# A change to a kernel

A Trainium2 kernel in raw Bass. Each change is traced through the code before it is run; then its result is given, and at the end why.

## The inputs

From the reference program:

~~~python
D_MODEL = 1024
BATCH = 1
SEQ = 128
DEPTH = 2
DEC_BATCH = 1
DEC_SEQ = 512
PAST_LEN = 128
GRID_W = 64
N_EVEN = (DEPTH + 1) // 2
N_ODD = DEPTH // 2
N_ATTN_LAYERS = N_EVEN
N_MOD = 6
EPS = 1e-6
CONV_WIDTH = 512
CONV_KERNEL = 31
N_HEADS = 8
N_KV_HEADS = 2
HEAD_DIM = 64
ATTN_WIDTH = N_HEADS * HEAD_DIM
KV_WIDTH = N_KV_HEADS * HEAD_DIM
Q_BLOCK = 128
ROPE_THETA = 10000.0
FOURIER_GROUPS = 4
FOURIER_GROUP_DIM = 128
FOURIER_WIDTH = FOURIER_GROUPS * FOURIER_GROUP_DIM
SHORT_WIDTH = 512
SHORT_KERNEL = 3
EVEN_IN = 2 * CONV_WIDTH + ATTN_WIDTH + 2 * KV_WIDTH
EVEN_OUT = CONV_WIDTH + ATTN_WIDTH
ODD_IN = FOURIER_WIDTH + 3 * SHORT_WIDTH
ODD_OUT = FOURIER_WIDTH + SHORT_WIDTH
PEER_HEADS = 8
PEER_KEYS = 128
PEER_EXPERTS = PEER_KEYS * PEER_KEYS
PEER_QDIM = 256
PEER_HALF = PEER_QDIM // 2
PEER_TOPK = 16
PEER_TOKEN_BLOCK = 128
kernel_name = 'hybrid_diffusion_prefix_trunk_step'
~~~

The reference program's inputs, by name, type and shape:

~~~text
x_prompt: float32 [1, 128, 1024]
x_sample: float32 [1, 512, 1024]
cache_k: float32 [1, 1, 128, 2, 64]
cache_v: float32 [1, 1, 128, 2, 64]
c: float32 [1, 1024]
c_ctx: float32 [1024]
w_mod: float32 [2, 1024, 6144]
b_mod: float32 [2, 6144]
norm_mix_g: float32 [2, 1024]
norm_ffn_g: float32 [2, 1024]
w_in_even: float32 [1, 1024, 1792]
w_out_even: float32 [1, 1024, 1024]
conv_dw_w: float32 [1, 31, 512]
conv_dw_b: float32 [1, 512]
conv_ln_g: float32 [1, 512]
conv_ln_b: float32 [1, 512]
q_norm_g: float32 [1, 64]
k_norm_g: float32 [1, 64]
w_in_odd: float32 [1, 1024, 2048]
w_out_odd: float32 [1, 1024, 1024]
short_conv_w: float32 [1, 3, 512]
peer_wq: float32 [2, 1024, 2048]
peer_keys: float32 [2, 8, 2, 128, 128]
peer_u: float32 [2, 16384, 1024]
peer_v: float32 [2, 16384, 1024]
final_norm_g: float32 [1024]
~~~

## The kernel

This version passes the check below. Parts that the changes do not touch are left out, as marked.

~~~python
from contextlib import ExitStack
import numpy as np
import concourse.bass as bass
from concourse import mybir
F32 = mybir.dt.float32
U32 = mybir.dt.uint32
ALU = mybir.AluOpType
ACT = mybir.ActivationFunctionType
AX = mybir.AxisListType.X
P = 128
D = 1024
DC = D // P
# ... lines 13 to 19 left out
NW = 3
NWA = 9
# ... lines 22 to 33 left out
HD = 64
# ... lines 35 to 37 left out
CTX, SMP = 0, 1
BLOCKS = {CTX: [0], SMP: [1, 2, 3, 4]}
PARTS = {(0, CTX): ((0, 1),), (0, SMP): ((0, 1), (1, 2), (2, 4)), (1, CTX): ((0, 1),), (1, SMP): ((0, 1), (1, 4))}
SINGLE = [(l, g, q) for (l, g), parts in PARTS.items() for q, (lo, hi) in enumerate(parts) if hi - lo == 1]
# ... lines 42 to 44 left out
BESIDE_HEAD = ((13, 14), (15, 16), (17, 18), (19, 20), (21, 22), (23,), (), ())
RATES = {(0, SMP): {"norm": 1, "vg": (5, 5, 5, 5), "vg_end": 2, "qkv": 5, "attend": (3, 5, 5, 5), "conv_norm": (4, 4, 4),
                    "out": (1, 1, 2), "norm2": (1, 1, 1), "slice": ((1, 3), (4, 4), 6)},
# ... lines 48 to 53 stand in the diff
CTX_EARLY = 14
ODD_STEPS = (("fT", 0), ("fT", 1), ("cv", 0), ("cv", 1), ("fT", 2), ("fT", 3),
             ("gb", 0), ("gb", 1), ("cv", 2), ("cv", 3), ("gb", 2), ("gb", 3))
# ... lines 57 to 71 left out
def plan_boxes():
    keys = []
    def mix(l, g):
# ... lines 75 to 80 stand in the diff
            keys.append(("modT",))
            keys.append(("cwT", l, g))
        if l == 0:
            for c in range(4):
                keys.append(("vg", g, c))
            if g == SMP:
                keys.append(("ckT", g))
            keys.append(("qkv", g, 0))
            for b in range(nb):
                if b + 1 < nb:
                    keys.append(("qkv", g, b + 1))
                keys.append(("qkT", g, b))
        else:
            for name, c in ODD_STEPS:
                keys.append((name, g, c))
            for b in range(nb):
                keys.append(("Y", g, b))
            for c in range(4):
                keys.append(("ffT", g, c))
        for q, (lo, hi) in enumerate(PARTS[l, g]):
            single = (l, g, q) in SINGLE
            if l == 0:
                for b in range(lo, hi):
                    keys.append(("S", g, b, 0))
                    for h in range(HEADS):
                        if h < HEADS - 1:
                            keys.append(("S", g, b, h + 1))
                        keys.append(("PT", g, b, h))
# ... lines 109 to 127 stand in the diff
                for s in range(4 * half, 4 * half + 4):
                    keys.append(("kyT", l, g, q, s))
                    for name in () if wide else ("q", "sc"):
                        for j in range(2):
                            keys.append((name, l, g, q, 2 * s + j))
                if wide:
                    keys.append(("qsT", l, g, q, half))
                    keys.append(("scs", l, g, q, half))
    keys.append(("condT",))
# ... lines 137 to 140 left out
    plan, uses, box = {}, [0] * BOXES, 0
    for k in keys:
# ... lines 143 to 150 left out
        box = (box + 1) % BOXES
    return plan
def plan_weights():
    order = []
    def mod(part):
        for s in range(HEADS * part, HEADS * part + HEADS):
            order.append((("wmod", 1, s), ("mod", s), 1))
    def last_use(s, g):
        return ("vg", g, 1 if s in (0, 2) else 3) if s < 4 else ("qkv", g, len(BLOCKS[g]) - 1)
    def mix(l, g):
        if (l, g) == (0, CTX):
            for kind, s in FIRST_ORDER:
                order.append((("wmod", 0, s), None, 1) if kind == "wmod" else (("win", 0, CTX, s), last_use(s, CTX), 1))
        elif l == 0:
            for s in (0, 2, 1, 3, 4, 5, 6):
                order.append((("win", l, g, s), last_use(s, g), 1))
        else:
            for s, (name, c) in ODD_SLICES:
                order.append((("win", l, g, s), (name, g, c), 1))
# ... lines 170 to 191 left out
    for entry in order:
        key, last, dmas = entry
# ... lines 194 to 196 left out
        slot = NWA - 1 if n == early - 1 else n % NWA if n < early else (n - early) % NW
# ... lines 198 to 202 left out
def build(nc, T, outs):
# ... lines 204 to 206 left out
    with ExitStack() as ctx:
# ... lines 208 to 213 left out
        modrow = dram("modrow", [2, 2, 6, D])
        sc = dram("sc", [80, P, 2, KEYS])
        ident = sb("ident", [P, P])
        ones = sb("ones", [P, P])
# ... lines 218 to 256 left out
        BC = sb("BC", [P, 3, D])
# ... lines 258 to 291 left out
        def S(*key):
            name = "_".join(str(k) for k in key)
            if name not in named:
                named[name] = sem(name)
            return named[name]
        def wait(eng, s, n):
            if n > 0:
                eng.wait_ge(s, n)
        class Chain:
            def __init__(self, eng, s):
                self.eng, self.s, self.n = eng, s, 0
            def __call__(self, ins):
                self.n += 1
                ins.then_inc(self.s, 1)
                self.eng.wait_ge(self.s, self.n)
        def rate(l, g, name, at=None):
            found = RATES.get((l, g), {}).get(name, ((0, 0),) if name == "slice" else 0)
            return found[at] if isinstance(found, tuple) else found
# ... lines 310 to 315 stand in the diff
            else:
                eng.wait_ge(S("stage_out", l, g, q, h % 2), 16 * (h // 2 + (0 if (l, g) == (0, CTX) else 1)))
        def fill(pe, key):
            box, use = boxes[key]
            if use:
                pe.wait_ge(box_free[box], use)
            return ps_box[box]
        def filled(ins, key):
            ins.then_inc(box_ready[boxes[key][0]], 1)
        def take(eng, key):
            box, use = boxes[key]
            eng.wait_ge(box_ready[box], use + 1)
            return ps_box[box]
        def give(ins, key):
            ins.then_inc(box_free[boxes[key][0]], 1)
# ... lines 331 to 336 stand in the diff
            elif slot < NW:
                home = w_slots[:, slot, 0:DC * WC]
            elif slot < NW + 4:
                home = v_ring[:, 2 * (slot - NW):2 * (slot - NW) + 2, :].rearrange("p n d -> p (n d)")
            else:
                home = seg_bufs[:, 2 * (slot - NW - 4):2 * (slot - NW - 4) + 2, :].rearrange("p n d -> p (n d)")
            return home.rearrange("p (c n) -> p c n", c=DC)
        def weight(pe, key):
            slot, count, _ = weights[key]
            pe.wait_ge(w_landed[slot], count)
            return slot_view(slot)
        def wide_view(slot):
            return slot_view(slot).rearrange("p c n -> p (c n)").rearrange("p (c n) -> p c n", c=2)
# ... lines 350 to 353 left out
        def load_weight(sp, key, src, col, extra=None):
            slot, _, before = weights[key]
            if before is not None and before[1] is None:
                sp.wait_ge(S("wmod_read", before[0][1]), before[0][2] + 1)
            elif before is not None and before[1][0] in ("wout_read", "wq_read"):
                sp.wait_ge(S(before[1][0]), before[1][1])
            elif before is not None:
                box, use = boxes[before[1]]
                sp.wait_ge(box_ready[box], use + 1)
            if key[0] == "wmod":
                sp.dma_start(wide_view(slot), mod_src(key[1], key[2])).then_inc(w_landed[slot], 16)
            elif key[0] == "wq" and key[1:4] + (key[4] // 4,) in WIDE:
                half, a = key[4] // 4, key[4] % 4
                sp.dma_start(wide_view(slot), src.rearrange("(a c p) n -> a p c n", a=4, p=P)[a][:, :, D * half:D * half + D]
                             ).then_inc(w_landed[slot], 16)
            elif key[0] == "wout" and key[1:4] in SINGLE:
                sp.dma_start(wide_view(slot), src.rearrange("(a c p) n -> a p c n", a=4, p=P)[key[4]]).then_inc(w_landed[slot], 16)
            else:
                sp.dma_start(slot_view(slot), src.rearrange("(c p) n -> p c n", p=P)[:, :, col:col + WC]).then_inc(w_landed[slot], 16)
            if extra is not None:
                sp.dma_start(weight_keys(key), extra).then_inc(w_landed[slot], 16)
# ... lines 375 to 480 left out
        def mod_rows_in(eng):
            for part in range(2):
# ... lines 483 to 485 left out
                for j in range(4):
                    eng.dma_start(mod_at(part, "bias")[32 * j:32 * j + 2, :].rearrange("g (m n) -> g m n", n=MC),
                                  bias[j].partition_broadcast(2)).then_inc(S("mod_in", part), 16)
                    eng.dma_start(mod_at(part, "gain")[32 * j:32 * j + 2, :], gain[j].partition_broadcast(2)).then_inc(S("mod_in", part), 16)
        block = ctx.enter_context(nc.Block())
        @block.sync
        def _(sp):
# ... lines 493 to 499 left out
            def row_home(l, m, j, row, at, n):
                sp.dma_start(modrow[l, :, m:m + n].rearrange("g m (j n) -> j g m n", j=4)[j],
# ... lines 502 to 506 left out
            def later_in(part):
                at = HEADS * WC * part
                bias = T["b_mod"][1, at:at + HEADS * WC].rearrange("(m j n) -> j m n", j=4, n=MC)
                for j in range(4):
                    sp.dma_start(t_seg[32 * j:32 * j + 2, 0:2 * MC].rearrange("g (m n) -> g m n", n=MC),
                                 bias[j].partition_broadcast(2)).then_inc(S("later_in"), 16)
                if part != 1:
                    gain = T["norm_ffn_g" if part else "norm_mix_g"][1].rearrange("(j n) -> j n", j=4)
                    for j in range(4):
                        sp.dma_start(later_gain[part][32 * j:32 * j + 2, :], gain[j].partition_broadcast(2)).then_inc(S("later_in"), 16)
# ... lines 517 to 519 left out
            def later_out(part):
                given(sp, ("mod", HEADS * part + HEADS - 1))
                if part != 1:
                    sp.wait_ge(S("later_row"), 1 if part == 0 else 2)
# ... lines 524 to 530 stand in the diff
                    sp.dma_start(sw_raw, T["short_conv_w"][0]).then_inc(S("cw_in", l, g), 16)
            def bc_in(l, g):
                load_bc(l, g, 1, 0, "bc_in")
                load_bc(l, g, 0, 1, "bc_in")
# ... lines 535 to 564 left out
            def gate_in(l, g):
                sp.wait_ge(S("h_tok", l, g), len(BLOCKS[g]))
                load_bc(l, g, 2, 2, "bc_gate")
                load_bc(l, g, 4, 0, "bc_ffn")
                load_bc(l, g, 3, 1, "bc_ffn")
            def out_in(l, g):
                gate_in(l, g)
                wout_in(l, g, 0)
            def prep(l, g, q):
# ... lines 574 to 582 stand in the diff
                box, use = boxes[("qs", 1, SMP, 0, 1)]
                sp.wait_ge(box_ready[box], use + 1)
                sp.dma_start(final_g, T["final_norm_g"].partition_broadcast(P)).then_inc(fg_landed, 16)
# ... lines 586 to 588 left out
            def load_gate(l, g):
                sp.dma_start(g_seg[:, :], modrow[l, g, 5].partition_broadcast(P)).then_inc(seg_landed, 16)
# ... lines 591 to 596 left out
            for n, (kind, s) in enumerate(FIRST_ORDER):
# ... lines 598 to 603 left out
                elif (kind, s) == ("wmod", 7):
                    tables_load()
                elif (kind, s) == ("wmod", 20):
# ... lines 607 to 610 left out
            load_bc(0, CTX, 2, 2, "bc_gate")
# ... lines 612 to 618 left out
            sp.wait_ge(S("mod_out", 0), 192)
            load_bc(0, CTX, 4, 0, "bc_ffn")
            load_bc(0, CTX, 3, 1, "bc_ffn")
# ... lines 622 to 630 stand in the diff
            sp.wait_ge(S("mod_out", 1), 64)
            later_in(1)
            later_weights(1)
# ... lines 634 to 715 left out
        def _(pe):
# ... lines 717 to 776 left out
            def slices(which):
                for s in which:
# ... lines 779 to 783 left out
            def later_slice(s):
                filled(mod_product(fill(pe, ("mod", s))[:, 0:MC], 1, s, True, True), ("mod", s))
            def mod_turn():
                pe.wait_ge(S("mod_taken"), 2)
                pe.wait_ge(S("mod_row"), 1)
                box = fill(pe, ("modT",))
# ... lines 790 to 796 left out
                filled(last, ("modT",))
            def cw_turn(l, g):
                rows = CW_ROWS if l == 0 else 3
                pe.wait_ge(S("cw_in", l, g), 16 * (4 if l == 0 else 1))
                box = fill(pe, ("cwT", l, g))
# ... lines 802 to 804 left out
                filled(last, ("cwT", l, g))
            def turn_h(l, g, name, ready, q=None, part=None):
                for b in range(*(part or ((0, len(BLOCKS[g])) if q is None else PARTS[l, g][q]))):
                    pe.wait_ge(S(ready, l, g), b + 1)
                    box = fill(pe, (name, l, g, b))
                    src = h_tile(b) if name == "hT" else h2_tile(l, g, b)
                    for c in range(DC):
# ... lines 812 to 817 stand in the diff
                return last
            def even_a(g, beside=lambda c: None):
# ... lines 820 to 822 left out
                for c in range(4):
                    wv = weight(pe, ("win", 0, g, c // 2))
                    wg = weight(pe, ("win", 0, g, 2 + c // 2))
                    box = fill(pe, ("vg", g, c))
                    proj_t(box[:, 512:512 + t], wg, (c % 2) * P, h)
                    filled(proj_t(box[:, 0:t], wv, (c % 2) * P, h), ("vg", g, c))
# ... lines 829 to 831 left out
            def even_qkv(g, beside=lambda: None):
                nb = len(BLOCKS[g])
                h = ht(g)
                if g == SMP:
                    pe.wait_ge(S("cache_dup"), 1)
                    box = fill(pe, ("ckT", g))
                    for v in range(2):
                        last = nc.tensor.transpose(box[:, v * P:(v + 1) * P], kdup[:, v * P:(v + 1) * P], ident[:, :])
                    filled(last, ("ckT", g))
                def project(b):
                    box = fill(pe, ("qkv", g, b))
# ... lines 843 to 847 left out
                    filled(last, ("qkv", g, b))
                project(0)
                for b in range(nb):
# ... lines 851 to 855 left out
                    box = fill(pe, ("qkT", g, b))
# ... lines 857 to 860 left out
                    filled(last, ("qkT", g, b))
            def attend(g, b, beside=lambda h: None):
                nk = n_keys(g)
                q, k = q_t(g), k_t(g)
                given(pe, ("qkT", g, len(BLOCKS[g]) - 1))
                def score(h):
                    lo = HD * (h % 2)
                    box = fill(pe, ("S", g, b, h))
                    for at in range(0, nk, 512):
                        to = min(nk, at + 512)
                        last = nc.tensor.matmul(box[:, at:to], q[lo:lo + HD, h // 2, b * P:(b + 1) * P],
                                                k[lo:lo + HD, h // 4, at:to], start=True, stop=True)
                    filled(last, ("S", g, b, h))
                score(0)
                for h in range(HEADS):
                    if h < HEADS - 1:
                        score(h + 1)
                    given(pe, ("S", g, b, h))
                    box = fill(pe, ("PT", g, b, h))
                    for kb in range(nk // P):
                        last = nc.tensor.transpose(box[:, kb * P:(kb + 1) * P], prob[:, kb * P:(kb + 1) * P], ident[:, :])
                    filled(last, ("PT", g, b, h))
                    rows(rate(0, g, "attend", b))
                    given(pe, ("PT", g, b, h))
                    box = fill(pe, ("O", g, b, h))
                    for kb in range(nk // P):
                        last = nc.tensor.matmul(box[:, 0:HD], prob_t[:, kb, :], v_t[:, kb, HD * (h // 4):HD * (h // 4) + HD],
                                                start=(kb == 0), stop=(kb == nk // P - 1))
                    filled(last, ("O", g, b, h))
                    beside(h)
                pe.wait_ge(S("o_unit", g), b + 1)
                box = fill(pe, ("oT", g, b))
                for c in range(4):
                    last = nc.tensor.transpose(box[:, c * P:(c + 1) * P], o_tok[:, c * P:(c + 1) * P], ident[:, :])
                filled(last, ("oT", g, b))
# ... lines 896 to 993 left out
            def scores_wide(l, g, q, half):
# ... lines 995 to 1022 left out
                box = fill(pe, ("scs", l, g, q, half))
                for n in range(8):
                    last = nc.tensor.matmul(box[:, n * P:(n + 1) * P], qs[:, n, :], ky[:, n // 2, n % 2, :], start=True, stop=True)
                filled(last, ("scs", l, g, q, half))
            def scores(l, g, q, first=0, end=8):
                lo, hi = PARTS[l, g][q]
                t = P * (hi - lo)
                given(pe, ("h2T", l, g, hi - 1))
                for s in range(first, end):
                    if (l, g, q, s // 4) in WIDE:
                        if s % 4 == 0:
                            scores_wide(l, g, q, s // 4)
                        continue
                    w = weight(pe, ("wq", l, g, q, s))
                    kr = weight_keys(("wq", l, g, q, s))
                    box = fill(pe, ("kyT", l, g, q, s))
                    for j in range(2):
                        last = nc.tensor.transpose(box[:, j * P:(j + 1) * P], kr[:, j, :], ident[:, :])
                    filled(last, ("kyT", l, g, q, s))
                    for j in range(2):
                        box = fill(pe, ("q", l, g, q, 2 * s + j))
                        filled(proj_t(box[:, 0:t], w, j * P, h2_t(l, g, q)), ("q", l, g, q, 2 * s + j))
                        rows(slice_rate(l, g, q, s // 4) // 2)
                    given(pe, ("kyT", l, g, q, s))
                    for j in range(2):
                        n = 2 * s + j
                        given(pe, ("q", l, g, q, n))
                        box = fill(pe, ("sc", l, g, q, n))
                        for b in range(hi - lo):
                            last = nc.tensor.matmul(box[:, b * P:(b + 1) * P], q_sb(l, g, q, j)[:, b * P:(b + 1) * P],
                                                    ky_sb(l, g, q)[:, j, :], start=True, stop=True)
                        filled(last, ("sc", l, g, q, n))
# ... lines 1055 to 1062 left out
            attend(CTX, 0, lambda h: slices(BESIDE_HEAD[h]))
            conv_norm(CTX, 0)
            mix_out(0, CTX, 0)
# ... lines 1066 to 1077 stand in the diff
            scores(0, SMP, 0)
            attend(SMP, 1, lambda h: later_slice(HEADS + h))
            conv_norm(SMP, 1)
            mix_out(0, SMP, 1)
            turn_h(0, SMP, "h2T", "h2_tok", 1)
            scores(0, SMP, 1)
            attend(SMP, 2, lambda h: later_slice(2 * HEADS + h))
            attend(SMP, 3)
# ... lines 1086 to 1088 left out
            scores(0, SMP, 2)
            rows(ROWS - place[1])
            start(3)
            rows(ROWS)
# ... lines 1093 to 1104 stand in the diff
            rows(TOPK + V_LAG + rate(1, SMP, "early"))
# ... lines 1106 to 1111 stand in the diff
            rows(ROWS - place[1])
            start(6)
            rows(TOPK + V_LAG + 4)
            mix_out(1, SMP, 1)
            turn_h(1, SMP, "h2T", "h2_tok", 1)
            scores(1, SMP, 1)
# ... lines 1118 to 1126 left out
        def _(act):
# ... lines 1128 to 1135 left out
            def spread_weights(i):
                wait(act, w_done, i + 1)
                wait(act, diag_done, GROUPS * i)
                for e in range(4):
                    for q in range(4):
                        dst, src = by_quarter(w_v[:, :], w_tok[:, :], e, q)
                        last = nc.scalar.activation(dst, src, ACT.Copy)
                last.then_inc(w_v_done, 1)
            def spread_indices(i, h):
                wait(act, topk_done, i + 1)
                wait(act, vsum_done, GROUPS * (i - 1))
                for e in range(4):
                    for q in range(4):
                        dst, src = by_quarter(idx_v[:, h % 2, :], idx[:, h % 2, :], e, q)
                        last = nc.scalar.activation(dst, src, ACT.Copy)
# ... lines 1151 to 1160 left out
            def take_h(seg):
# ... lines 1162 to 1165 left out
                nc.scalar.activation(h_cur[:, :], src, ACT.Copy).then_inc(h_ready, 1)
            def seg_square(seg):
                wait(act, x_new, seg + 1)
                chain(nc.scalar.activation(t_seg[:, :], x_home(seg), ACT.Square, accum_out=seg_st[:, 0:1]))
                nc.scalar.activation(seg_st[:, 1:2], seg_st[:, 0:1], ACT.Sqrt, bias=eps[:, 0:1], scale=1.0 / D).then_inc(ss_done, 1)
# ... lines 1171 to 1205 left out
            def odd_rows(g, name, c):
# ... lines 1207 to 1209 left out
                elif (name, c) == ("gb", 1):
                    rows(rate(1, g, "cv_end"))
            def cond():
                give(nc.scalar.activation(cond_t[:, :], take(act, ("condT",))[:, 0:16], ACT.Silu), ("condT",))
            def small_in():
# ... lines 1215 to 1217 left out
                for h in range(10):
                    act.dma_start(gain[:, HD * h:HD * (h + 1)],
                                  T["q_norm_g" if h < 8 else "k_norm_g"][0].partition_broadcast(P)).then_inc(S("gain_in", CTX), 16)
            def cw_sb(l, g):
                rows = CW_ROWS if l == 0 else 3
                box = take(act, ("cwT", l, g))
                dst = cw if l == 0 else cw_odd
# ... lines 1225 to 1230 stand in the diff
                n = rate(l, g, "norm") if q is None else rate(l, g, "norm2", q)
                if q is None and l == 1:
                    act.wait_ge(x_new, hi + g)
                elif q is None:
# ... lines 1235 to 1237 left out
                for b in range(lo, hi):
# ... lines 1239 to 1243 left out
                    nc.scalar.activation(st[:, at + 4 + b:at + 5 + b], st[:, at + b:at + b + 1], ACT.Sqrt, bias=eps[:, 0:1],
                                         scale=1.0 / D).then_inc(S("rms", name, l, g), 1)
# ... lines 1246 to 1250 left out
            def h_sb(l, g, name, b, q):
                if (l, g, name) == (0, CTX, "hT"):
                    homes = (take(act, ("modT",)), h_cur)
                    for n in range(2):
                        last = nc.scalar.activation(mod_t[:, 16 * n:16 * n + 16].rearrange("p (j n) -> p j n", j=2),
                                                    homes[n][:, :].rearrange("p (j n) -> p j n", j=2)[:, :, 0:8], ACT.Copy)
                    give(last, ("modT",))
                    given(act, ("modT",))
                box = take(act, (name, l, g, b))
                if (l, g, name) == (0, CTX, "hT"):
                    for c in range(DC):
                        at = 8 * (c // 2) + 2 * (c % 2)
                        last = nc.scalar.activation(ht(g)[:, c, :], box[:, c * P:(c + 1) * P], ACT.Identity,
                                                    scale=mod_t[:, at + 4:at + 5], bias=mod_t[:, at:at + 1])
                    give(last, (name, l, g, b))
                    return
                dst, at = (ht(g), b * P) if q is None else (h2_t(l, g, q), (b - PARTS[l, g][q][0]) * P)
                give(nc.scalar.activation(dst[:, :, at:at + P], box[:, :].rearrange("p (c t) -> p c t", c=8), ACT.Copy),
                     (name, l, g, b))
            def even_a(g):
                t = tokens(g)
                for c in range(4):
                    box = take(act, ("vg", g, c))
# ... lines 1274 to 1278 left out
            def even_qkv(g):
                off = 1 if g == SMP else 0
                if g == SMP:
                    box = take(act, ("ckT", g))
                    give(nc.scalar.activation(k_t(g)[:, :, 0:P], box[:, 0:256].rearrange("p (v t) -> p v t", v=2), ACT.Copy,
                                              scale=HD ** -0.5), ("ckT", g))
                for b in range(len(BLOCKS[g])):
                    box = take(act, ("qkv", g, b))
                    if b:
                        act.wait_ge(S("rot", g), b)
                    elif g == SMP:
                        act.wait_ge(S("cache_dup"), 1)
                    nc.scalar.activation(raw[:, 0:QK], box[:, 0:QK], ACT.Copy)
                    give(nc.scalar.activation(v_t[:, b + off, :], box[:, QK:QK + P], ACT.Copy), ("qkv", g, b))
                    rows(rate(0, g, "qkv"))
                    act.wait_ge(S("qk_ss", g), b + 1)
                    nc.scalar.activation(st[:, 34:44], st[:, 24:34], ACT.Sqrt, bias=eps[:, 0:1], scale=1.0 / HD).then_inc(S("qk_rms", g), 1)
                    box = take(act, ("qkT", g, b))
                    nc.scalar.activation(q_t(g)[:, :, b * P:(b + 1) * P], box[:, 0:512].rearrange("p (c t) -> p c t", c=4), ACT.Copy)
                    give(nc.scalar.activation(k_t(g)[:, :, (b + off) * P:(b + off + 1) * P],
                                              box[:, 512:768].rearrange("p (v t) -> p v t", v=2), ACT.Copy,
                                              scale=HD ** -0.5), ("qkT", g, b))
            def attend(g, b):
                nk = n_keys(g)
                def take_o(h):
                    give(nc.scalar.activation(o_tok[:, h * HD:(h + 1) * HD], take(act, ("O", g, b, h))[:, 0:HD], ACT.Copy),
                         ("O", g, b, h))
                if b > 1:
                    act.wait_ge(S("o_unit", g), b - 1)
                for h in range(HEADS):
                    n = b * HEADS + h
                    box = take(act, ("S", g, b, h))
                    act.wait_ge(S("row_max", g), n + 1)
                    if n:
                        bx, use = boxes[("PT", g, (n - 1) // 8, (n - 1) % 8)]
                        act.wait_ge(box_ready[bx], use + 1)
                    give(nc.scalar.activation(prob[:, 0:nk], box[:, 0:nk], ACT.Exp, bias=st[:, 44 + n % 2:45 + n % 2],
                                              accum_out=o_sum(b)[:, h:h + 1]), ("S", g, b, h))
                    if h:
                        take_o(h - 1)
                    box = take(act, ("PT", g, b, h))
                    if n:
                        bx, use = boxes[("O", g, (n - 1) // 8, (n - 1) % 8)]
                        act.wait_ge(box_ready[bx], use + 1)
# ... lines 1323 to 1328 stand in the diff
                box = take(act, ("oT", g, b))
                give(nc.scalar.activation(cat(b)[:, 4:8, :], box[:, 0:512].rearrange("p (c t) -> p c t", c=4), ACT.Copy),
                     ("oT", g, b))
            def conv_norm(g, q):
# ... lines 1333 to 1338 left out
                box = take(act, ("var", g, q))
                give(nc.scalar.activation(small(1)[:, 0:t], box[:, 0:t], ACT.Sqrt, bias=eps[:, 0:1]), ("var", g, q))
                rows(rate(0, g, "conv_norm", q) // 2)
                act.wait_ge(S("conv_unit", g), q + 1)
                for c in range(4):
                    nc.scalar.activation(cat_row(c, lo, hi), by_block(out[:, c, :]), ACT.Silu, scale=cw[:, c, CONVK + 1:CONVK + 2],
                                         bias=cw[:, c, CONVK + 2:CONVK + 3]).then_inc(S("cat_a", g), 1)
            def odd_a(g):
                t = tokens(g)
                for name, c in ODD_STEPS:
                    if name == "fT":
                        box = take(act, ("fT", g, c))
                        give(nc.scalar.activation(f_t(g)[:, c, :], box[:, 0:t], ACT.Copy), ("fT", g, c))
                    elif name == "cv":
                        box = take(act, ("cv", g, c))
                        if c:
                            given(act, ("cv", g, c - 1))
                        nc.scalar.activation(gc_sb[:, 0:t], box[:, 0:t], ACT.Copy).then_inc(S("gc", g), 1)
                    odd_rows(g, name, c)
            def odd_fft(g):
                t = tokens(g)
                for b in range(len(BLOCKS[g])):
                    box = take(act, ("Y", g, b))
                    give(nc.scalar.activation(y_tok(g)[:, b].rearrange("p c n -> p (c n)"), box[:, :], ACT.Copy), ("Y", g, b))
                    rows(rate(1, g, "Y"))
                for c in range(4):
                    box = take(act, ("ffT", g, c))
                    give(nc.scalar.activation(cat_row(c, 0, len(BLOCKS[g])), by_block(box[:, 0:t]), ACT.Copy), ("ffT", g, c))
# ... lines 1367 to 1389 left out
            def scores(l, g, q, first=0, end=8):
                lo, hi = PARTS[l, g][q]
                t = P * (hi - lo)
                for s in range(first, end):
                    if (l, g, q, s // 4) in WIDE:
                        if s % 4 == 0:
                            scores_wide(l, g, q, s // 4)
                        continue
                    box = take(act, ("kyT", l, g, q, s))
                    give(nc.scalar.activation(ky_sb(l, g, q), box[:, 0:256].rearrange("p (j k) -> p j k", j=2), ACT.Copy),
                         ("kyT", l, g, q, s))
                    for j in range(2):
                        box = take(act, ("q", l, g, q, 2 * s + j))
                        give(nc.scalar.activation(q_sb(l, g, q, j), box[:, 0:t], ACT.Copy), ("q", l, g, q, 2 * s + j))
                        rows(slice_rate(l, g, q, s // 4) // 2)
                    direct = (l, g) == (0, CTX) and s < 2
                    kept = n_held(l, g, q)
                    for j in range(2):
                        n = 2 * s + j
                        box = take(act, ("sc", l, g, q, n))
                        if kept:
                            last = nc.scalar.activation(held(l)[:, :, s, j, :], box[:, 0:P * kept].rearrange("p (b k) -> p b k", b=kept),
                                                        ACT.Copy)
                        if hi - lo > kept:
                            if j == 0 and s >= (4 if (l, g) == (0, CTX) else 2):
                                stored(act, l, g, q, s - 2)
                            dst = s_buf[:, s, j, :] if direct else stage(l, g, q, s % 2)[:, j, :]
                            last = nc.scalar.activation(dst, box[:, P * kept:t], ACT.Copy)
                        give(last, ("sc", l, g, q, n))
                    given(act, ("sc", l, g, q, 2 * s + 1))
                    if kept:
                        act.sem_inc(S("held", l), 1)
                    if direct:
                        act.sem_inc(s_landed[s], 16)
                    elif hi - lo > kept:
                        act.dma_start(sc[8 * seg_of(l, g, hi - 1) + s].rearrange("p j k -> p (j k)"),
                                      stage(l, g, q, s % 2).rearrange("p j k -> p (j k)")
                                      ).then_inc(S("stage_out", l, g, q, s % 2), 16)
# ... lines 1428 to 1436 left out
            attend(CTX, 0)
            conv_norm(CTX, 0)
            norm(0, CTX, "h2T", 0)
            scores(0, CTX, 0, 0, 4)
            exps(0, 0)
# ... lines 1442 to 1447 stand in the diff
            norm(0, SMP, "hT")
            all_stored(0, CTX, 0)
            even_a(SMP)
            even_qkv(SMP)
            attend(SMP, 0)
# ... lines 1453 to 1455 left out
            scores(0, SMP, 0)
            all_stored(0, SMP, 0)
            attend(SMP, 1)
# ... lines 1459 to 1461 left out
            scores(0, SMP, 1)
            all_stored(0, SMP, 1)
            attend(SMP, 2)
            attend(SMP, 3)
# ... lines 1466 to 1468 left out
            scores(0, SMP, 2)
            all_stored(0, SMP, 2)
            rows(ROWS - place[1])
            start(3)
            rows(ROWS)
# ... lines 1474 to 1486 stand in the diff
            rows(TOPK + V_LAG + rate(1, SMP, "early"))
# ... lines 1488 to 1493 stand in the diff
            all_stored(1, SMP, 0)
            rows(ROWS - place[1])
# ... lines 1496 to 1499 left out
            scores(1, SMP, 1)
# ... lines 1501 to 1510 left out
        def _(dve):
            chain = Chain(dve, dve_chain)
            nc.vector.memset(eps[:, :], EPS)
            nc.vector.memset(ones[:, :], 1.0 / 512).then_inc(S("ones_set"), 1)
# ... lines 1515 to 1617 left out
            def odd_rows(g, name, c):
# ... lines 1619 to 1621 left out
                elif (name, c) == ("gb", 1):
                    rows(rate(1, g, "cv_end"))
            def mod_vector(part, m):
# ... lines 1625 to 1628 left out
                for j in range(4):
                    row = mod_at(part, "row")[32 * j:32 * j + 2, at:at + MC]
                    ins = nc.vector.tensor_tensor(row, src[32 * j:32 * j + 2, :], mod_at(part, "bias")[32 * j:32 * j + 2, at:at + MC], ALU.add)
# ... lines 1632 to 1635 left out
            def scaled(rows, at, gains):
                for j in range(4):
                    row = rows[32 * j:32 * j + 2, at:at + MC]
                    ins = nc.vector.scalar_tensor_tensor(row, row, 1.0, gains[32 * j:32 * j + 2, :], ALU.add, ALU.mult)
                return ins
            def slices(which):
                for s in which:
                    if s % 4 == 3:
                        mod_vector(int(s >= MOD_SLICES[1][0]), s // 4)
            def later_slice(s):
                part, at = s // HEADS, MC * (s % HEADS // 4)
                dve.wait_ge(S("later_in"), 16 * (8, 12, 20)[part])
                box = take(dve, ("mod", s))
                if s % 4:
                    given(dve, ("mod", s - 1))
                row = t_seg[0:98, at:at + MC]
                give(nc.vector.tensor_tensor(row, box[0:98, 0:MC], row, ALU.add), ("mod", s))
                if is_scale(s) and s % 4 == 3:
                    given(dve, ("mod", s))
                    scaled(t_seg, at, later_gain[part]).then_inc(S("later_row"), 1)
            def unit_rows():
                dve.wait_ge(S("rms", "hT", 0, CTX), 1)
                chain(nc.vector.reciprocal(st[:, 8:9], st[:, 4:5]))
                nc.vector.tensor_scalar(h_tile(0), XM[:, 0, :], st[:, 8:9], None, ALU.mult).then_inc(S("h_tok", 0, CTX), 1)
            def norm(l, g, name, q=None, part=None, beside=True):
# ... lines 1661 to 1669 stand in the diff
                    chain(nc.vector.reciprocal(r, st[:, at + 4 + b:at + 5 + b]))
                    dst = h_tile(b) if name == "hT" else h2_tile(l, g, b)
                    chain(nc.vector.scalar_tensor_tensor(dst, x_rows(l, g, b, q is not None), r, BC[:, 0, :], ALU.mult, ALU.mult))
                    nc.vector.tensor_tensor(dst, dst, BC[:, 1, :], ALU.add).then_inc(S("h_tok" if name == "hT" else "h2_tok", l, g), 1)
                    if beside:
                        rows(rate(l, g, "norm") if q is None else rate(l, g, "norm2", q))
            def even_a(g, beside=lambda c: None):
# ... lines 1677 to 1680 left out
                for c in range(4):
                    dve.wait_ge(S("sig", g), c + 1)
                    box = take(dve, ("vg", g, c))
                    give(nc.vector.tensor_tensor(u[:, c, PAD:PAD + t], box[:, 0:t], small(c)[:, 0:t], ALU.mult), ("vg", g, c))
# ... lines 1685 to 1726 left out
            def conv(g, q, lo, hi):
# ... lines 1728 to 1736 left out
                for j in range(lo, hi):
                    for c in range(4):
# ... lines 1739 to 1742 left out
                        else:
                            dve.wait_ge(S("conv", g), done + 4 * j + c - 3)
                            ins = nc.vector.scalar_tensor_tensor(out[:, c, :], src, cw[:, c, j:j + 1], out[:, c, :],
                                                                 ALU.mult, ALU.add)
                        ins.then_inc(S("conv", g), 1)
            def attend(g, b, q, taps, beside=lambda h: None, later=lambda h: None):
                nk = n_keys(g)
                def row_max(h):
                    n = b * HEADS + h
                    box = take(dve, ("S", g, b, h))
                    nc.vector.tensor_reduce(st[:, 44 + n % 2:45 + n % 2], box[:, 0:nk], AX, ALU.max,
                                            negate=True).then_inc(S("row_max", g), 1)
                row_max(0)
                for h in range(HEADS):
                    n = b * HEADS + h
                    if h:
                        later(h - 1)
                    if h < HEADS - 1:
                        row_max(h + 1)
                    rows(rate(0, g, "attend", b))
                    lo = taps[0] + (taps[1] - taps[0]) * h // HEADS
                    hi = taps[0] + (taps[1] - taps[0]) * (h + 1) // HEADS
                    conv(g, q, lo, hi)
                    beside(h)
                later(HEADS - 1)
                dve.wait_ge(S("o_raw", g), b + 1)
                chain(nc.vector.reciprocal(o_sum(b), o_sum(b)))
                o = o_tok.rearrange("p (h d) -> p h d", d=HD)
                nc.vector.tensor_tensor(o, o, o_sum(b).unsqueeze(2).to_broadcast([P, HEADS, HD]), ALU.mult).then_inc(S("o_unit", g), 1)
            def conv_norm(g, q):
# ... lines 1773 to 1775 left out
                box = take(dve, ("mean", g, q))
                dve.wait_ge(S("conv", g), 4 * CONVK * (q + 1))
                give(nc.vector.tensor_tensor(out, out, box[:, 0:t].unsqueeze(1).to_broadcast([P, 4, t]), ALU.subtract), ("mean", g, q))
# ... lines 1779 to 1783 left out
            def odd_a(g):
# ... lines 1785 to 1788 left out
                for name, c in ODD_STEPS:
                    dst = cat_row(4 + c, 0, len(BLOCKS[g]))
                    if name == "gb":
                        box = take(dve, ("gb", g, c))
                        give(nc.vector.tensor_tensor(dst, dst, by_block(box[:, 0:t]), ALU.mult), ("gb", g, c))
# ... lines 1794 to 1797 left out
                    box = take(dve, ("cv", g, c))
                    give(nc.vector.tensor_tensor(s_pad[:, 1:t + 1], gc_sb[:, 0:t], box[:, 512:512 + t], ALU.mult), ("cv", g, c))
# ... lines 1800 to 1806 left out
                rows(n)
            def scores(l, g, q, first=0, end=8):
                n = rate(l, g, "slice", q)
# ... lines 1810 to 1816 stand in the diff
                    dve.wait_ge(S("out_half"), SINGLE.index((l, g, q)) + 1)
                    for half in range(2):
                        at = slice(512 * half, 512 * half + 512)
                        box = take(dve, key) if half else ps_box[boxes[key][0]]
                        ins = nc.vector.tensor_tensor(small(half)[:, :], box[:, at], BC[:, 2, at], ALU.mult)
                        if half:
                            give(ins, key)
# ... lines 1824 to 1832 left out
                for s in range(4):
                    for b in range(lo, hi):
                        box = take(dve, ("out", l, g, s, b))
                        tmp = small(n)[:, 0:WC]
                        give(nc.vector.tensor_tensor(tmp, box[:, 0:WC], BC[:, 2, s * WC:(s + 1) * WC], ALU.mult), ("out", l, g, s, b))
# ... lines 1838 to 1853 left out
            attend(CTX, 0, 0, (CTX_EARLY, CONVK), lambda h: slices(BESIDE_HEAD[h]))
# ... lines 1855 to 1933 left out
    grid_w, half, theta = 64, HD // 2, 10000.0
# ... lines 1935 to 1939 left out
    for part, n, scale in ((0, 2, 1), (1, 4, 2)):
# ... lines 1941 to 1951 left out
    given = {name: _np.ascontiguousarray(inputs[name]) for name in _INS}
# ... lines 1953 to 1960 left out
~~~

## The check

Each version is built for the chip and then run in the instruction-level simulator with its race detector on. The run must end, and the outputs must be finite and agree with the reference within bounds. A version can fail by a data race, a semaphore race, a deadlock, NaN or inf, wrong values, a read of memory that it has not written, or a refusal by the build. The simulator fills memory that was never written with NaN and refuses most reads of bytes that still belong to an earlier tile. The race detector takes semaphore waits and drains, with what follows from them, as order. Queue order serves between TensorE's matmuls and transposes, except in the row-tile case below; on another engine it does not order a compute instruction's write after an earlier compute instruction's read, whatever the distance. It also counts as data races, when nothing orders them, two engines on one PSUM bank and 32-partition quadrant, reads included; two matmuls from different row tiles of one tiling mode into one bank and quadrant; and two Pool instructions in which different Q7 cores both read or both write the same 16 partitions, the cores being counted from each operand's start partition. A wait on an engine's compute instruction covers its earlier compute instructions. Most reads of SBUF or PSUM bytes last written under another tensor's name are refused, padding included.

## Change 1, to the kernel above

~~~diff
--- before.py
+++ after.py
@@ -48,6 +48,7 @@
          (1, CTX): {"norm": 2, "f": 1, "cv": 2, "Y": 1, "ff": 1, "out": (1,), "norm2": (2,), "slice": ((4, 4),)},
          (1, SMP): {"early": 4, "norm": 1, "f": 2, "f_end": 4, "cv": 8, "cv_end": 4, "Y": 1, "ff": 2, "out": (1, 2),
                     "norm2": (1, 1), "slice": ((1, 3), 4)}}
+SPREAD_AT = {1: 2, 2: 4, 3: 3}
 MOD_PARTS = {0: 0, 1: 1, 2: 2}
 OUT_ORDER = (2, 3, 0, 1)
 APART = ("win", 0, SMP, 3)
@@ -75,6 +76,8 @@
         nb = len(BLOCKS[g])
         if (l, g) == (1, CTX):
             keys.append(("cwT", l, g))
+        if l == 1:
+            keys.extend([("bc", l, g, 1), ("bc", l, g, 0)])
         for b in range(nb):
             keys.append(("hT", l, g, b))
         if (l, g) == (0, CTX):
@@ -109,19 +112,26 @@
                         keys.append(("O", g, b, h))
                         if g == SMP and b in MOD_PARTS:
                             keys.append(("mod", HEADS * MOD_PARTS[b] + h))
+                        if g == SMP and b == 0 and h in SPREAD_AT:
+                            keys.append(("bc", l, g, SPREAD_AT[h]))
                     keys.append(("oT", g, b))
                 keys.append(("mean", g, q))
                 if single:
                     keys.append(("out", l, g, q))
                 keys.append(("var", g, q))
-            elif single:
-                keys.append(("out", l, g, q))
+            else:
+                if q == 0:
+                    keys.extend([("bc", l, g, m) for m in (2, 4, 3)])
+                if single:
+                    keys.append(("out", l, g, q))
             for s in range(0 if single else 4):
                 for b in range(lo, hi):
                     keys.append(("out", l, g, s, b))
             for b in range(lo, hi):
                 keys.append(("h2T", l, g, b))
             for half in range(2):
+                if (l, g, half) == (0, CTX, 1):
+                    keys.extend([("bc", 0, SMP, 1), ("bc", 0, SMP, 0)])
                 wide = (l, g, q, half) in WIDE
                 if wide:
                     keys.append(("qs", l, g, q, half))
@@ -310,6 +320,12 @@
         def slice_rate(l, g, q, half):
             found = rate(l, g, "slice", q)
             return found[half] if (l, g, q) in SINGLE else found
+        def rows_spread(eng, l, g, *which):
+            for m in which:
+                if (l, g) == (0, CTX):
+                    eng.wait_ge(S(BC_OF[m][1], l, g), 16 * BC_OF[m][2])
+                else:
+                    given(eng, ("bc", l, g, m))
         def stored(eng, l, g, q, h):
             if (l, g, q, h // 4) in WIDE:
                 eng.wait_ge(S("heads_out", l, g, q, h // 4), 16)
@@ -331,6 +347,7 @@
         def given(eng, key):
             box, use = boxes[key]
             eng.wait_ge(box_free[box], use + 1)
+        BC_OF = {1: (0, "bc_in", 2), 0: (1, "bc_in", 2), 2: (2, "bc_gate", 1), 4: (0, "bc_ffn", 2), 3: (1, "bc_ffn", 2)}
         def slot_view(slot):
             if slot == NWA:
                 home = AR[:, Q_AT:Q_AT + DC * WC]
@@ -524,7 +541,10 @@
                 for j in range(4):
                     row_home(1, 2 * part, j, t_seg, 0, 2)
             def load_bc(l, g, m, slot, name):
-                sp.dma_start(BC[:, slot, :], modrow[l, g, m].partition_broadcast(P)).then_inc(S(name, l, g), 16)
+                if (l, g) == (0, CTX):
+                    sp.dma_start(BC[:, slot, :], modrow[l, g, m].partition_broadcast(P)).then_inc(S(name, l, g), 16)
+                else:
+                    sp.dma_start(BC[0:1, slot, :], modrow[l, g, m:m + 1]).then_inc(S(name, l, g), 16)
             def mix_in(l, g):
                 bc_in(l, g)
                 if g == CTX:
@@ -574,9 +594,10 @@
                 for s in range(8):
                     load_weight(sp, ("wq", l, g, q, s), T["peer_wq"][l], s * WC,
                                 extra=T["peer_keys"][l].rearrange("h j k d -> k (h j) d")[:, 2 * s:2 * s + 2, :])
-                    if s == 4 and (l, g) == (0, CTX):
+                    if s == 3 and (l, g) == (0, CTX):
                         sp.wait_ge(S("h2_tok", l, g), 1)
                         bc_in(0, SMP)
+                    if s == 4 and (l, g) == (0, CTX):
                         x_in(SMP, 0, 1)
                         load_gate(0, CTX)
             def final_in():
@@ -622,9 +643,9 @@
             prep(0, CTX, 0)
             even_in(SMP)
             prep_end(0, CTX, 0)
+            gate_in(0, SMP)
             later_in(0)
             later_weights(0)
-            gate_in(0, SMP)
             wout_in(0, SMP, 0)
             later_out(0)
             prep(0, SMP, 0)
@@ -812,6 +833,14 @@
                         last = nc.tensor.transpose(box[:, c * P:(c + 1) * P], src[:, c * P:(c + 1) * P], ident[:, :])
                     filled(last, (name, l, g, b))
                     rows(rate(l, g, "norm") if q is None else rate(l, g, "norm2", q))
+            def spread_rows(l, g, *which):
+                for m in which:
+                    slot, name, n = BC_OF[m]
+                    pe.wait_ge(S(name, l, g), 16 * n)
+                    box = fill(pe, ("bc", l, g, m))
+                    for at in (0, 512):
+                        last = nc.tensor.matmul(box[:, at:at + 512], ones[0:1, :], BC[0:1, slot, at:at + 512], start=True, stop=True)
+                    filled(last, ("bc", l, g, m))
             def proj_t(out, w, col, h):
                 for c in range(DC):
                     last = nc.tensor.matmul(out, w[:, c, col:col + P], h[:, c, :], start=(c == 0), stop=(c == DC - 1))
@@ -1066,12 +1095,14 @@
             turn_h(0, CTX, "h2T", "h2_tok", 0)
             scores(0, CTX, 0, 0, 2)
             start(0)
-            scores(0, CTX, 0, 2, 8)
+            scores(0, CTX, 0, 2, 4)
+            spread_rows(0, SMP, 1, 0)
+            scores(0, CTX, 0, 4, 8)
             rows(TOPK)
             turn_h(0, SMP, "hT", "h_tok")
             even_a(SMP)
             even_qkv(SMP)
-            attend(SMP, 0, later_slice)
+            attend(SMP, 0, lambda h: (later_slice(h), spread_rows(0, SMP, *((SPREAD_AT[h],) if h in SPREAD_AT else ()))))
             conv_norm(SMP, 0)
             mix_out(0, SMP, 0)
             turn_h(0, SMP, "h2T", "h2_tok", 0)
@@ -1093,12 +1124,15 @@
             start(4)
             rows(TOPK + V_LAG + 2)
             cw_turn(1, CTX)
+            spread_rows(1, CTX, 1, 0)
             turn_h(1, CTX, "hT", "h_tok")
             odd_a(CTX)
             odd_fft(CTX)
+            spread_rows(1, CTX, 2, 4, 3)
             mix_out(1, CTX, 0)
             turn_h(1, CTX, "h2T", "h2_tok", 0)
             scores(1, CTX, 0)
+            spread_rows(1, SMP, 1, 0)
             turn_h(1, SMP, "hT", "h_tok", part=(0, 3))
             rows(ROWS - place[1])
             start(5)
@@ -1106,6 +1140,7 @@
             turn_h(1, SMP, "hT", "h_tok", part=(3, 4))
             odd_a(SMP)
             odd_fft(SMP)
+            spread_rows(1, SMP, 2, 4, 3)
             mix_out(1, SMP, 0)
             turn_h(1, SMP, "h2T", "h2_tok", 0)
             scores(1, SMP, 0)
@@ -1225,6 +1260,10 @@
                 if l == 0:
                     act.wait_ge(S("xm_in", g), 16)
                 give(nc.scalar.activation(dst, box[:, 0:4 * rows].rearrange("p (c r) -> p c r", c=4), ACT.Copy), ("cwT", l, g))
+            def spread_rows(l, g, *which):
+                for m in which:
+                    box = take(act, ("bc", l, g, m))
+                    give(nc.scalar.activation(BC[:, BC_OF[m][0], :], box[:, :], ACT.Copy, scale=512.0), ("bc", l, g, m))
             def norm(l, g, name, q=None, part=None):
                 lo, hi = part or ((0, len(BLOCKS[g])) if q is None else PARTS[l, g][q])
                 at = 0 if name == "hT" else 12
@@ -1323,6 +1362,8 @@
                     give(nc.scalar.activation(prob_t[:, 0:nk // P, :], box[:, 0:nk].rearrange("p (b n) -> p b n", n=P), ACT.Copy),
                          ("PT", g, b, h))
                     rows(rate(0, g, "attend", b))
+                    if g == SMP and b == 0 and h in SPREAD_AT:
+                        spread_rows(0, SMP, SPREAD_AT[h])
                 take_o(HEADS - 1)
                 given(act, ("O", g, b, HEADS - 1))
                 act.sem_inc(S("o_raw", g), 1)
@@ -1442,6 +1483,7 @@
             exps(1, 1)
             take_h(0)
             start(0)
+            spread_rows(0, SMP, 1, 0)
             stored(act, 0, CTX, 0, 2)
             load_s(2, 2)
             scores_wide(0, CTX, 0, 1, beside=lambda: rows(TOPK))
@@ -1474,13 +1516,16 @@
             start(4)
             rows(TOPK + V_LAG + 2)
             cw_sb(1, CTX)
+            spread_rows(1, CTX, 1, 0)
             norm(1, CTX, "hT")
             odd_a(CTX)
             odd_fft(CTX)
+            spread_rows(1, CTX, 2, 4, 3)
             mix_out(1, CTX, 0)
             norm(1, CTX, "h2T", 0)
             scores(1, CTX, 0)
             all_stored(1, CTX, 0)
+            spread_rows(1, SMP, 1, 0)
             norm(1, SMP, "hT", part=(0, 3))
             rows(ROWS - place[1])
             start(5)
@@ -1488,6 +1533,7 @@
             norm(1, SMP, "hT", part=(3, 4))
             odd_a(SMP)
             odd_fft(SMP)
+            spread_rows(1, SMP, 2, 4, 3)
             mix_out(1, SMP, 0)
             norm(1, SMP, "h2T", 0)
             scores(1, SMP, 0)
@@ -1661,9 +1707,9 @@
                 lo, hi = part or ((0, len(BLOCKS[g])) if q is None else PARTS[l, g][q])
                 at = 0 if name == "hT" else 12
                 if q is None:
-                    dve.wait_ge(S("bc_in", l, g), 32)
+                    rows_spread(dve, l, g, 1, 0)
                 else:
-                    dve.wait_ge(S("bc_ffn", l, g), 32)
+                    rows_spread(dve, l, g, 4, 3)
                 for b in range(lo, hi):
                     dve.wait_ge(S("rms", name, l, g), b + 1)
                     r = st[:, at + 8 + b:at + 9 + b]
@@ -1810,7 +1856,7 @@
                 rows(4 * sum(n) if (l, g, q) in SINGLE else n * (end - first))
             def mix_out(l, g, q):
                 lo, hi = PARTS[l, g][q]
-                dve.wait_ge(S("bc_gate", l, g), 16)
+                rows_spread(dve, l, g, 2)
                 if hi - lo == 1:
                     rows(rate(l, g, "out", q) * 3)
                     key = ("out", l, g, q)
~~~

### Trace

1. Hunks in order.
- `SPREAD_AT = {1: 2, 2: 4, 3: 3}`: head to row number in `attend(SMP, 0)`.
- `plan_boxes`: `("bc", l, g, m)` keys before `hT` for layer 1; after `mod` at heads 1, 2, 3 of SMP block 0; before `out` for layer 1; and before half 1 of (0, CTX). Later PSUM box and use numbers shift.
- `rows_spread`: DVE waits either on the DMA semaphore (0, CTX) or on `box_free` of the bc box.
- `BC_OF`: m to (BC slot, semaphore, DMA count).
- `load_bc`: outside (0, CTX), one row into `BC[0:1, slot, :]`.
- `prep`: `bc_in(0, SMP)` moves from s == 4 to s == 3.
- SP body: `gate_in(0, SMP)` moves ahead of `later_in(0)`.
- PE `spread_rows`: K=1 matmuls of `ones[0:1, :]` with the BC row, into a box.
- PE calls: between scores 4 and 8 of CTX, in `attend(SMP, 0)`, and four in layer 1.
- ACT `spread_rows`: copy of the box to `BC[:, slot, :]` with scale 512, plus the matching calls, one inside `attend` after `rows`.
- DVE `norm` and `mix_out`: waits through `rows_spread`.

2. Operands. `modrow[l, g, m:m + 1]` is [1, 1024] and `BC[0:1, slot, :]` is [1, 1024]. lhsT `ones[0:1, :]` is [1, 128] and rhs is [1, 512], so each output is [128, 512] fp32, which is 2048 bytes, one bank. The box is 1024 wide: `box[:, :]` goes to eight 128-column blocks in `h_sb`. The two matmuls at 0 and 512 fall in separate banks, so `start=True` on each clears nothing of the other. `ones` holds 1.0/512 and the ACT copy multiplies by 512; both are powers of two, so the value is restored. The operands close.

3. Who writes and who reads BC? SP loads row 0 and increments the named semaphore. PE waits `16 * n`: `bc_in` 32, `bc_gate` 16, `bc_ffn` 32, matching two, one and two DMAs. PE reads, then `filled` increments `box_ready`. ACT `take`s, writes all partitions and `give`s. DVE waits that `box_free`. PE read, ACT overwrite and DVE read are therefore ordered.

4. Can a new load overtake DVE's old reads? `bc_in(0, SMP)` at s == 3 still follows `sp.wait_ge(S("h2_tok", l, g), 1)`, which the last DVE reader of BC slots 0 and 1 raises. `gate_in` waits `h_tok` for every block before touching slots 0 to 2. ACT's write comes behind SP's load through PE, so it inherits that order. This closes.

5. Does the CTX half order match? Keys: half 0, then `("bc", 0, SMP, 1)`, `("bc", 0, SMP, 0)`, then half 1. PE: `scores(..., 2, 4)`, `spread_rows(0, SMP, 1, 0)`, `scores(..., 4, 8)`. ACT: scores 0 to 4, the spread, then `scores_wide` for half 1. SP sends the rows after wq slice 3 and before slice 4, so PE need not get slice 4 first. It closes. Layer 1 calls also follow the key order: `cwT`, bc 1, bc 0, `hT`; later bc 2, 4, 3, `out`.

6. Does the moved `gate_in(0, SMP)` stall SP? It waits `h_tok` = 4 for SMP, from DVE's norm. That norm needs bc 1 and 0, already sent in `prep(0, CTX, 0)`, and not the later weights behind `gate_in`. No cycle is printed there. The move is also needed so the rows arrive before heads 1 to 3.

7. The spread within `attend(SMP, 0)` puts a new ACT wait inside a lookahead loop. Key order from the start of the block, numbered:
S0=0, S1=1, PT0=2, O0=3, mod0=4, S2=5, PT1=6, O1=7, mod1=8, bc(m=2)=9, S3=10.
PE matches it: at h=1, `score(h + 1)` fills S2, then PT1, O1, then the lambda runs `later_slice(1)` and `spread_rows(0, SMP, 2)`.

8. What frees S2? Only ACT's Exp: `give(nc.scalar.activation(prob[:, 0:nk], ... ACT.Exp ...), ("S", g, b, h))` with h=2. DVE's `row_max(2)` takes S2 without giving it. ACT at h=1 runs: Exp on S1, `take_o(0)`, copy PT1, `rows`, then `spread_rows(0, SMP, SPREAD_AT[1])`, whose `take(act, ("bc", 0, SMP, 2))` blocks until PE fills bc. Exp on S2 lies behind it on the same queue.

9. Does PE need S2's box before it fills bc? Boxes rotate with `box = (box + 1) % BOXES`. The PSUM page of the Trainium skill gives 8 banks of 2 KiB per partition; a box is 1024 fp32, two banks, so at most four boxes exist.
- BOXES = 4: bc at 9 reuses the box of 9 - 4 = 5, which is S2. `pe.wait_ge(box_free[box], use)` needs Exp on S2.
- BOXES = 3 (two banks kept for the accumulation in `rows`): mod1 at 8 reuses 8 - 3 = 5, again S2. PE stops before it reaches bc.
Either way PE waits for ACT's Exp on S2 and ACT waits for PE's bc box.

10. Was the wait for S2 harmless before? Without bc, ACT at h=1 passed directly to h=2. S2 was filled, `row_max(2)` had been issued by DVE at its h=1, and PT1 was filled, so Exp freed S2 and PE went on. The new `take` in front of Exp removes that escape.

11. Can an omitted line break the cycle? Lines 143 to 150 inside the box loop are left out and might place some kinds elsewhere. If `mod` keys left a rotation of three, the order S2, PT1, O1, bc would still put bc on S2's box. Only a rotation of four without `mod`, or pinned kinds, would escape; nothing printed shows either. `box_free` counts whole uses, so an earlier release cannot stand in for S2's.

12. Heads 2 and 3 have the same shape: bc(m=4) follows S3, PT2, O2, mod2, and bc(m=3) follows S4, PT3, O3, mod3. The spreads outside `attend` carry no lookahead fill waiting on ACT work queued behind them, so they do not show this cycle.

13. Weighing: data order, operands, scale and counts close. The remaining fault is a circular wait at head 1 of `attend(SMP, 0)`, independent of timing, reached in the first sample block. The forecast is a deadlock; the omitted lines of the box plan are the only doubt.

Verdict before the run: it deadlocks (chance of passing: 14 in 100).

### Result

The version deadlocked.

~~~text
DeadlockException: Deadlock detected!
simulate(): machine quiescent with 26 timeline(s) still parked — deadlock:
  Core 0: PE waits for ACT, ACT waits for PE.
  Core 0: PE is stuck at I-11118 (Matmult, kernel.py:916): box_free0 (Sem142) is 47 and must be >= 48. ACT I-18248 (Activation, kernel.py:1266) would add 1, but ACT is stuck at it; 174 more instructions would add to it.
  Core 0: ACT is stuck at I-18248 (Activation, kernel.py:1266): box_ready0 (Sem140) is 48 and must be >= 50. PE I-11122 (Matmult, kernel.py:916) would add 1, but comes 4 instructions after I-11118, where PE is stuck; 173 more instructions would add to it.
  Core 0: PL is stuck at I-1036 (RegisterMove, just before kernel.py:688): dots_done (Sem118) is 68 and must be >= 69. DVE I-32360 (ISA, kernel.py:1569) would add 1, but comes 4 instructions after I-23507, where DVE is stuck; 1211 more instr
~~~

## Trying a fix

Step 8 found the cycle. Box 0 holds S2, `box_free0` being 47; PE stops filling O at 48, before bc, which ACT awaits at `box_ready0` 50. Two boxes likely rotate. ACT must release S2 and O1 first. The message's PL line is cut.

~~~diff
--- before.py
+++ after.py
@@ -1356,4 +1356,6 @@
                     if h:
                         take_o(h - 1)
+                        if g == SMP and b == 0 and h - 1 in SPREAD_AT:
+                            spread_rows(0, SMP, SPREAD_AT[h - 1])
                     box = take(act, ("PT", g, b, h))
                     if n:
@@ -1363,6 +1365,4 @@
                          ("PT", g, b, h))
                     rows(rate(0, g, "attend", b))
-                    if g == SMP and b == 0 and h in SPREAD_AT:
-                        spread_rows(0, SMP, SPREAD_AT[h])
                 take_o(HEADS - 1)
                 given(act, ("O", g, b, HEADS - 1))
~~~

ACT now runs Exp on S(h+1) and `take_o(h)` before taking bc, so PE can fill O, mod and bc in its unchanged key order; ACT then frees bc before PT(h+1). Heads 1, 2 and 3 are all mended, and no count changes. The spreads outside `attend` have no such lookahead. What remains is a second fault in the layer 1 spreads, whose SP waits are left out, or an ordering gap in BC that the deadlock hid. Chance of passing: 83 in 100.

The patched version passed the check.

The run confirms that the circular wait is gone and that no fault lay hidden behind it in the simulator; the patched version was not run on a chip. The patch cures the fault and keeps the whole change: only ACT's copy of each row moves one head later, behind that head's Exp. "Two boxes likely rotate" rests on `BOXES`, which is left out. No other printed spread needs mending.

## Why change 1 failed

The deciding rule comes from the code: `fill` refills a box only after its previous use is released, while each engine's stream goes in order, so a take must not stand ahead of a release that its own fill needs. Before the change ACT went from the PT copy of one head through `rows` to the Exp of the next, with no take of a box that PE fills behind the next head's S, and that Exp released the box filled early. A chip running these waits would hang as well (not run).

The trace in hindsight. The forecast of a deadlock was right. Steps 7, 8 and 10 decided it. Step 9 is off in its rotation: "BOXES = 4: bc at 9 reuses the box of 9 - 4 = 5" and "8 - 3 = 5". With two boxes, which the message makes likely, 7 - 2 = 5: PE stops at O1, before mod1 and bc. Step 9 left the smaller rotation out, guessing at the omitted `BOXES`. Step 11 rested on the left-out lines of the box plan; the result settles that doubt, since nothing there breaks the cycle. The trace named no second fault, and the patched version showed none.

To carry over. When a new produce-and-take pair goes into a loop whose producer fills the next head's box early, check that no release the producer needs before the new fill is queued behind the consumer's new take, for every rotation length the printed lines allow.
